# A change to a kernel

A Trainium2 kernel in raw Bass. Each change is traced through the code before it is run; then its result is given, and at the end why.

## The inputs

From the reference program:

~~~python
D_MODEL = 1024
BATCH = 1
SEQ = 256
DEPTH = 2
DEC_BATCH = 8
DEC_SEQ = 1
PAST_LEN = 2048
PAGE_SIZE = 128
POOL_WIDTH = D_MODEL // 2
POOL_WINDOWS = (2, 4, 8, 16)
POOL_GROUPS = len(POOL_WINDOWS)
POOL_GROUP_DIM = POOL_WIDTH // POOL_GROUPS
POOL_BUF = max(POOL_WINDOWS) - 1
RET_HEADS = 8
RET_HEAD_DIM = 64
RET_WIDTH = RET_HEADS * RET_HEAD_DIM
RET_CHUNK = 128
ROPE_THETA = 10000.0
MIX_WIDTH = POOL_WIDTH + RET_WIDTH
IN_WIDTH = POOL_WIDTH + 4 * RET_WIDTH
D_FF = 2816
N_EXPERTS = 8
TOP_K = 2
D_FF_EXPERT = 1408
N_DENSE = (DEPTH + 1) // 2
N_MOE = DEPTH // 2
PLE_DIM = 256
NORM_EPS = 1e-6
kernel_name = "hymba_pool_retention_moe_step"
_drawn_inputs = setup_inputs
def setup_inputs(seed: int = 0) -> dict:
    key = jax.random.key(seed)
    ks = jax.random.split(key, 24)
    f32 = jnp.float32
    nrm = lambda k, s, sc: jax.random.normal(k, s, f32) * sc
    return {
        "x_prompt": nrm(ks[0], (BATCH, SEQ, D_MODEL), 1.0),
        "x_sample": nrm(ks[1], (DEC_BATCH, DEC_SEQ, D_MODEL), 1.0),
        "state_pool": nrm(ks[2], (DEPTH, DEC_BATCH, POOL_BUF, POOL_WIDTH), 1.0),
        "state_ret": nrm(ks[3], (DEPTH, DEC_BATCH, RET_HEADS, RET_HEAD_DIM, RET_HEAD_DIM), 0.5),
        "p_prompt": nrm(ks[4], (DEPTH, BATCH, SEQ, PLE_DIM), 1.0),
        "p_sample": nrm(ks[5], (DEPTH, DEC_BATCH, DEC_SEQ, PLE_DIM), 1.0),
        "norm1": 1.0 + nrm(ks[6], (DEPTH, D_MODEL), 0.05),
        "w_in": nrm(ks[7], (DEPTH, D_MODEL, IN_WIDTH), D_MODEL ** -0.5),
        "w_pool": nrm(ks[8], (DEPTH, POOL_GROUPS, POOL_GROUP_DIM, POOL_GROUP_DIM), POOL_GROUP_DIM ** -0.5),
        "pool_scale": 1.0 + nrm(ks[9], (DEPTH, POOL_WIDTH), 0.1),
        "w_o": nrm(ks[10], (DEPTH, MIX_WIDTH, D_MODEL), MIX_WIDTH ** -0.5),
        "norm2": 1.0 + nrm(ks[11], (DEPTH, D_MODEL), 0.05),
        "ffn_w_gate": nrm(ks[12], (N_DENSE, D_MODEL, D_FF), D_MODEL ** -0.5),
        "ffn_w_up": nrm(ks[13], (N_DENSE, D_MODEL, D_FF), D_MODEL ** -0.5),
        "ffn_w_down": nrm(ks[14], (N_DENSE, D_FF, D_MODEL), D_FF ** -0.5),
        "moe_router": nrm(ks[15], (N_MOE, D_MODEL, N_EXPERTS), D_MODEL ** -0.5),
        "moe_w_gate": nrm(ks[16], (N_MOE, N_EXPERTS, D_MODEL, D_FF_EXPERT), D_MODEL ** -0.5),
        "moe_w_up": nrm(ks[17], (N_MOE, N_EXPERTS, D_MODEL, D_FF_EXPERT), D_MODEL ** -0.5),
        "moe_w_down": nrm(ks[18], (N_MOE, N_EXPERTS, D_FF_EXPERT, D_MODEL), D_FF_EXPERT ** -0.5),
        "w_ple": nrm(ks[19], (DEPTH, PLE_DIM, D_MODEL), PLE_DIM ** -0.5),
        "w_ple_gate": nrm(ks[20], (DEPTH, D_MODEL, D_MODEL), D_MODEL ** -0.5),
        "final_norm": 1.0 + nrm(ks[21], (D_MODEL,), 0.05),
    }
def setup_inputs(seed=0):
    import zlib
    import numpy as np
    out = dict(_drawn_inputs(seed))
    spreads = {}
    factors = {}
    for name, (base, spread) in spreads.items():
        noise = np.random.default_rng([zlib.crc32(name.encode()), seed]).standard_normal(out[name].shape)
        drawn = base * np.exp(spread * noise) if base else spread * noise
        out[name] = __import__('jax').numpy.asarray(drawn.astype(out[name].dtype))
    for name, factor in factors.items():
        out[name] = (out[name] * factor).astype(out[name].dtype)
    return out
~~~

## The kernel

This version passes the check below. Parts that the changes do not touch are left out, as marked.

~~~python
from contextlib import ExitStack
import numpy as np
import concourse.bass as bass
from concourse import mybir
F32 = mybir.dt.float32
F32R = mybir.dt.float32r
I32 = mybir.dt.int32
ALU = mybir.AluOpType
ACT = mybir.ActivationFunctionType
AX_X = mybir.AxisListType.X
P = 128
D = 1024
# ... lines 13 to 15 left out
T = NP + NS
# ... lines 17 to 48 left out
def constants():
    f = np.float32
    c = np.zeros((P, NCONST), f)
# ... lines 52 to 70 left out
    dec = np.zeros((P, 2, RC, CH), f)
# ... lines 72 to 83 left out
    wsel = np.zeros((NS * BUF, PC, NS), f)
# ... lines 85 to 136 left out
U_MIX, A_MIX, F_MIX = [0], [0], [0]
U_WO, U_FF, U_PLE, A_WO, A_FF, A_PLE, F_FF = [], [], [], [], [], [], []
for _l in range(DEPTH):
# ... lines 140 to 143 left out
    A_WO.append(A_MIX[_l] + 2 * len(W_IN))
    A_FF.append(A_WO[_l] + 2 * len(W_O))
    A_PLE.append(A_FF[_l] + (STEP_CHUNKS, 0)[_l])
    A_MIX.append(A_PLE[_l] + 2 * DC)
    F_FF.append(F_MIX[_l] + len(W_IN) + len(W_O))
    F_MIX.append(F_FF[_l] + (STEP_FULL, 0)[_l] + PLE_FULL)
N_UNITS = U_MIX[DEPTH]
PART_COLS = [(DC if kind != "down" else EC) * w * P for kind, _, w, _, _ in PART]
COLS, LOADS = [], []
def add_load(*cols):
    LOADS.append((len(COLS), len(cols)))
    COLS.extend(cols)
for _l in range(DEPTH):
    for _spec in W_IN + W_O:
        add_load(_spec[2] * _spec[4])
    if _l == 0:
        for _w in PART_COLS * 2:
            add_load(_w)
    else:
        for _kind, _e in PHASES:
            if _kind == "gu":
                for _ in range(DC):
                    add_load(FE, FE)
            else:
                for _f in range(0, EC, 2):
                    add_load(*[D] * min(2, EC - _f))
    for _spec in PLEU:
        add_load(_spec[2] * _spec[4])
assert len(COLS) == N_UNITS
def ring(sizes, room, fresh=-1):
    at, taken, out = 0, [], []
    for k, n in enumerate(sizes):
        if at + n > room or k == fresh:
            at = 0
        last = max((i for i, (a, b) in enumerate(taken) if a < at + n and at < b), default=-1)
        out.append((at, last))
        taken.append((at, at + n))
        at += n
    return out
LOW_RING = ring([sum(COLS[u:u + n]) for u, n in LOADS], LOW_COLS)
HIGH_AT, HIGH_LAST = zip(*ring(COLS, HIGH_COLS, U_FF[0] + PART_UNITS + 2 * GROUPS))
LOW_AT, LANDING, LOAD_AFTER = [], [], []
for _i, (_u, _n) in enumerate(LOADS):
    _at, _last = LOW_RING[_i]
    LOAD_AFTER.append(max(sum(LOADS[_last]) if _last >= 0 else 0, *LOAD_AFTER[-1:], 0))
    for _j in range(_n):
        LOW_AT.append(_at)
        LANDING.append(_i)
        _at += COLS[_u + _j]
    assert _i < LANDINGS or LOAD_AFTER[_i] >= sum(LOADS[_i - LANDINGS])
def split_table():
    out, first = {}, U_FF[1]
    for v in range(first + AHEAD, U_PLE[1] + AHEAD):
        u = max(HIGH_LAST[v] + 1, first)
        while sum(COLS[u:v]) > LOOK:
            u += 1
        out.setdefault(min(u, U_PLE[1] - 1), []).append(v)
    return out
SPLIT_AT = split_table()
def chunk_table():
    table, count = {}, 0
    def unit(u, chunks):
        nonlocal count
        for n in chunks[:-1]:
            count += 1
            table[n] = (False, count)
        table[chunks[-1]] = (True, u + 1)
    for l in range(DEPTH):
        for j in range(len(W_IN)):
            unit(U_MIX[l] + j, [A_MIX[l] + 2 * j, A_MIX[l] + 2 * j + 1])
        for j in range(len(W_O)):
            unit(U_WO[l] + j, [A_WO[l] + 2 * j, A_WO[l] + 2 * j + 1])
        assert count == F_FF[l]
        count += (STEP_FULL, 0)[l]
        unit(U_PLE[l], [A_PLE[l] + m for m in range(DC)])
        for j in range(4):
            unit(U_PLE[l] + 1 + j, [A_PLE[l] + 8 + 2 * j, A_PLE[l] + 9 + 2 * j])
    return table
CHUNK_FULL = chunk_table()
PARTS_AT = {0: 0, 1: 8, 2: 16, 3: 24, 5: 32}
SQUARES_AT = {1: 0, 3: 8, 4: 16, 6: 24}
GAIN = {0: 0, 1: 2, 3: 1}
# ... lines 226 to 233 stand in the diff
ROPE_AFTER = {4: 0, 5: 1}
LAST = (["norm2"], ["tr0", "tr2", "tr4", "lg", "tr1", "lt", "tr3", "tr5", "rt", "pos", "over"])
TOKEN_ORDER = (0, 2, 4, 1, 3, 5)
SIDE = {}
_at = 0
for _l in range(DEPTH):
    for _group in AFTER + [LAST[_l]]:
        for _s in _group:
            SIDE[_l, _s] = _at
            _at += 1
SIDE[DEPTH, "norm1"] = _at
SIDE_MOE = _at
HID_ORDER = ((0, 1, 2),) + ((2, 0, 1),) * (NE - 1)
PAIRS, STEPS_IN = NE // 2, DC // 2
VALS = NE + 2
BY_DMA = NE - 2
SPARE = T + CAP
GATHER_AFTER = {1: 0, 5: 1, 7: 2, 9: 3}
HID_AFTER = {3: (2, 0), 7: (1,)}
FIRST_GATHER_AFTER = {1: 2, 3: 3}
FIRST_RG_AFTER = 9
RG_AFTER = 10
FIRST_HID_AFTER = {2: 0, 3: 1, 4: 2}
SUM_AFTER = {11: (0, 1), 12: (2, 3), 13: (4, 5), 14: (6, 7)}
LAST_SCATTER_AFTER = {3: (0, 1), 5: (2, 3), 7: (4, 5), 9: (6, 7)}
def hid_turn(e, b):
    return 3 * e + HID_ORDER[e].index(b)
def hid_slot(e, f):
    return f if f < 8 else 8 + 3 * (e % 2) + f - 8
OVER_PE, OVER_DVE = 1 + EC + DC, 2 + EC + DC
def program(nc, t):
    with ExitStack() as ctx:
        at = [16512]
        def place(name, shape, dt=F32, offset=None):
            n = 4 * int(np.prod(shape[1:]))
            if offset is None:
                offset = at[0]
                at[0] += (n + 31) // 32 * 32
            return nc.alloc_sbuf_tensor_at(name, list(shape), dt, offset=offset)
        def sem(name):
            return ctx.enter_context(nc.semaphore(name))
        const = place("const", [P, NCONST])
        low_at = at[0]
        raw = place("raw", [P, LOW_COLS])
        wlo = place("wlo", [P, LOW_COLS], F32R, low_at)
        whi = place("whi", [P, HIGH_COLS], F32R)
        h = place("h", [P, DC, T])
        x_at, ple_at = at[0], at[0] + 8 * DC * T
        xh = place("xh", [P, DC, T], F32R)
        xl = place("xl", [P, DC, T], F32R)
        ph = place("ph", [P, 2, T], F32R)
        pl = place("pl", [P, 2, T], F32R)
        gains = place("gains", [P, 5, DC])
        pscale = place("pscale", [P, DEPTH, PC])
        ssum = place("ssum", [P, T])
        sq = place("sq", [P, 2, T])
        rstd = place("rstd", [P, T])
        hrow = place("hrow", [HEADS, RC, P])
        wr = place("wr", [P, DC, NE])
        arena = at[0]
        qk = place("qk", [P, 2, RC, T])
        first = place("first", [P, DC, T], F32, arena)
        wsum_at = at[0]
        wsum = place("wsum", [P, PC, PAD + T])
        v = place("v", [P, RC, T], F32, wsum_at)
        sg = place("sg", [P, RC, T])
        upad = place("upad", [P, PC, PAD + T])
        sbd = place("sbd", [P, RC, P])
        o = place("o", [P, RC, T])
        S = place("S", [P, NS, RC, HD])
        kv_at = at[0]
        vb = [place("vb0", [P, NS // 2, RC, HD], F32, ple_at), place("vb1", [P, NS // 2, RC, HD])]
        buf = place("buf", [NS * BUF, POOL_W])
        utail = place("utail", [BUF + NS, POOL_W], F32, at[0] - 4 * POOL_W)
        s2 = place("s2", [P, RC, HD])
        vs2 = place("vs2", [64, RC, HD])
        qm = place("qm", [P, NS, RC, 2])
        wpool = place("wpool", [P, PC, P])
        pin = place("pin", [P, 2, T])
        mix_at = at[0]
        mh = place("mh", [P, DC, T], F32R)
# ... lines 315 to 386 left out
        acc_full, acc_free = sem("acc_full"), sem("acc_free")
        side_full, side_free = sem("side_full"), sem("side_free")
        part_hi, part_lo, sq_ready, ss_added = sem("part_hi"), sem("part_lo"), sem("sq_ready"), sem("ss_added")
        std_ready = sem("std_ready")
        zeroed, cosed, roped, silu_g = sem("zeroed"), sem("cosed"), sem("roped"), sem("silu_g")
# ... lines 392 to 410 left out
        sum_clear, sum_added, sum_in = sem("sum_clear"), sem("sum_added"), sem("sum_in")
# ... lines 412 to 428 left out
        def h_final(eng, stage, m):
# ... lines 430 to 432 left out
            else:
# ... lines 434 to 440 left out
                eng.wait_ge(acc_free, first + m + 1)
# ... lines 442 to 451 left out
        summed = nc.dram_tensor("summed", [SPARE, D], F32, kind="Internal").ap()
# ... lines 453 to 540 left out
        def _(pe):
# ... lines 542 to 548 left out
            def chunk(at, n, u, k, w, m, xhi, xlo, row_ready=None):
                if at >= 4:
                    pe.wait_ge(acc_free, n - 3)
# ... lines 552 to 584 left out
            def two_chunks(u, n, xhi, xlo, before):
# ... lines 586 to 588 left out
                for first_row in (0, 4):
                    for c in range(2):
                        if first_row == 0:
                            pe.wait_ge(acc_free, n + c - 3)
# ... lines 593 to 599 left out
            def four_chunks(u, n, before, norm, norm_after):
                for first_row, rows in ((0, 6), (6, 2)):
                    for c in range(4):
                        if first_row == 0:
                            pe.wait_ge(lo_ready, u + c // 2 + 1)
                            pe.wait_ge(acc_free, n + c - 3)
# ... lines 606 to 654 left out
            def side_step(l, name):
# ... lines 656 to 674 left out
                elif name[:2] in ("kt", "vt"):
# ... lines 676 to 678 left out
                    else:
                        pe.wait_ge(acc_free, A_MIX[l] + 12)
# ... lines 681 to 683 left out
                elif name == "vs":
                    pe.wait_ge(const_in, 64)
                    pe.wait_ge(acc_free, A_MIX[l] + 12)
# ... lines 687 to 695 left out
                elif name == "win":
# ... lines 697 to 700 left out
                elif name in ("S1", "S2"):
                    blk = int(name == "S2")
                    pe.wait_ge(side_free, SIDE[l, "vt1"] + 1)
# ... lines 704 to 706 left out
                elif name in ("o0", "o1"):
# ... lines 708 to 710 left out
                    if blk:
                        pe.wait_ge(side_free, SIDE[l, "S1"] + 1)
# ... lines 713 to 722 left out
                elif name == "tail":
                    pe.wait_ge(acc_free, A_MIX[l] + 16)
# ... lines 725 to 870 left out
            def experts():
                pe.wait_ge(acc_free, A_FF[1])
# ... lines 873 to 955 left out
            for l in range(DEPTH):
                if l:
                    four_chunks(U_MIX[1], A_MIX[1], PARTS_AT[3], (1, "norm1"), 2)
                for j in range(10):
                    if j > 1:
                        unit_pair(U_MIX[l] + j, A_MIX[l] + 2 * j, xh, xl, between=l if j == 9 else None)
# ... lines 962 to 967 left out
                for first_row in (0, PC):
# ... lines 969 to 971 left out
                    for m in range(4):
# ... lines 973 to 977 left out
                        if first_row == 0:
                            pe.wait_ge(acc_free, n - 3)
# ... lines 980 to 994 left out
                if l:
                    for name in LAST[1][3:-1]:
                        if name == "pos":
                            pe.wait_ge(acc_free, A_FF[1])
# ... lines 999 to 1021 left out
        def _(act):
# ... lines 1023 to 1060 left out
            def gate(l, m):
# ... lines 1062 to 1065 left out
                act.activation(sgp[:, m % 2, :], bank[n % 4][:, 0:T], ACT.Sigmoid).then_inc(acc_free, 1)
# ... lines 1067 to 1071 left out
            def feed_forward():
                for half in range(2):
                    n = Count(half)
                    for i, (kind, c, w, a, _) in enumerate(PART):
# ... lines 1076 to 1078 left out
                        for m in range(w):
                            if kind == "gate":
                                act.wait_ge(acc_free, n.chunk + (a + m + 1))
                                act.activation(tg[:, m, :], tg[:, m, :], ACT.Silu).then_inc(silu_f, 1)
                            elif kind == "up":
                                act.wait_ge(acc_free, n.chunk + (a + m + 1))
# ... lines 1085 to 1116 left out
            def experts():
# ... lines 1118 to 1144 left out
                for m in range(DC + 3):
                    if m < DC:
                        chunk_full(act, A_PLE[1] + m)
                        act.activation(esb[1][:, m, :], bank[(A_PLE[1] + m) % 4][:, 0:T], ACT.Copy).then_inc(acc_free, 1)
# ... lines 1149 to 1170 left out
            for l in range(DEPTH):
                for j in range(10):
# ... lines 1173 to 1175 left out
                    if j >= 8:
                        for c in range(2 * (j - 8), 2 * (j - 8) + 2):
                            act.wait_ge(acc_free, A_MIX[l] + 16 + c + 1)
# ... lines 1179 to 1239 left out
                        finish_one(6, 2 * j)
                    gate(l, 2 * j + 1)
                    if j == 3:
                        act.activation(rstd[0:1, 0:1], rstd[0:1, 0:1], ACT.Sqrt)
                    if not (l and j >= 2):
                        finish_one(6 if l else 3, 2 * j)
                    finish_one(6 if l else 3, 2 * j + 1)
            norm(DEPTH, "norm1")
        @block.vector
        def _(dve):
            steps = 0
            def step(ins):
                nonlocal steps
                steps += 1
                ins.then_inc(dve_step, 1)
                dve.wait_ge(dve_step, steps)
            def lo(u):
                dve.wait_ge(hi_ready, u + 1)
                dve.tensor_tensor(unit_lo(u), unit_raw(u), unit_hi(u).bitcast(F32), ALU.subtract).then_inc(lo_ready, 1)
            def ahead(u):
                if u + AHEAD < N_UNITS:
                    lo(u + AHEAD)
            def finish(stage, m):
                n = PARTS_AT[stage] + m
                dve.wait_ge(part_hi, n + 1)
                if stage in GAIN:
                    dve.scalar_tensor_tensor(out=xl[:, m, :], in0=h[:, m, :], scalar=gains[:, GAIN[stage], m:m + 1],
                                             in1=xh[:, m, :].bitcast(F32), op0=ALU.mult,
                                             op1=ALU.subtract).then_inc(part_lo, 1)
                else:
                    dve.tensor_tensor(ml[:, m, :], h[:, m, :], mh[:, m, :].bitcast(F32), ALU.subtract).then_inc(part_lo, 1)
            def feed_forward():
                for half in range(2):
                    n = Count(half)
                    for i, (kind, c, w, a, full) in enumerate(PART):
                        lo(n.unit + i + AHEAD)
                        if i + half == 0:
                            side_step(0, "norm2")
                        for m in range(w):
                            if m < w - 1:
                                dve.wait_ge(acc_full, n.full + (full + 1))
                            else:
                                dve.wait_ge(unit_used, n.unit + (i + 1))
                            b = bank[(n.chunk + a + m) % 4][:, 0:T]
                            if kind == "gate":
                                dve.tensor_tensor(tg[:, m, :], b, rstd[:, :], ALU.mult).then_inc(acc_free, 1)
                            elif kind == "up":
                                dve.wait_ge(scaled_f, n.hidden + (c + m + 1))
                                dve.tensor_tensor(hv[:, m, :], b, tg[:, m, :], ALU.mult).then_inc(acc_free, 1)
                            else:
                                dve.tensor_tensor(h[:, c, :], h[:, c, :], b, ALU.add).then_inc(acc_free, 1)
                        if kind == "up":
                            for m in range(w):
                                dve.wait_ge(f_hi, n.hidden + (c + m + 1))
                                dve.tensor_tensor(fl[:, c + m, :], hv[:, m, :], fh[:, c + m, :].bitcast(F32),
                                                  ALU.subtract).then_inc(f_lo, 1)
            def side(l, name):
                dve.wait_ge(side_full, SIDE[l, name] + 1)
                return bank[side_bank(l, name)]
            def side_step(l, name):
                if name in ("norm1", "norm2"):
                    dve.wait_ge(std_ready, NORM_ORDER[l, name] + 1)
                    dve.reciprocal(rstd[:, :], rstd[:, :]).then_inc(side_free, 1)
                    dve.wait_ge(side_free, SIDE[l, name] + 1)
                    return
                b = side(l, name)
                if name[:2] == "kt":
                    last = dve.tensor_tensor(kz[:, int(name[2]), :].rearrange("p (a d) -> p a d", a=HEADS),
                                             b[:, :].rearrange("p (a d) -> p a d", a=HEADS),
                                             C("zeta").unsqueeze(2).to_broadcast([P, HEADS, HD]), ALU.mult)
                elif name[:2] == "vt":
                    last = dve.tensor_copy(vpad[:, int(name[2]), :, 0:3:2, :],
                                           b[:, :].rearrange("p (c a e) -> p c a e", c=RC, a=2))
                elif name == "vs":
                    dve.wait_ge(zeroed, 5 * (l + 1))
                    src = b[0:NS, :].rearrange("p (c a e) -> p c a e", c=RC, a=2)
                    dve.tensor_copy(vs2[0:NS, :, :], src[:, :, 0, :])
                    last = dve.tensor_copy(vs2[32:32 + NS, :, :], src[:, :, 1, :])
                elif name[:2] == "sc":
                    hp = int(name[3])
                    last = dve.tensor_tensor(sc[:, hp, :, :], b[:, :].rearrange("p (c n) -> p c n", c=RC),
                                             decay[:, hp, :, :], ALU.mult)
                elif name == "win":
                    last = dve.tensor_tensor(wsum[:, :, PAD + NP:], b[:, 0:PC * NS].rearrange("p (g s) -> p g s", g=PC),
                                             upad[:, :, PAD + NP:], ALU.add)
                elif name == "S1":
                    dve.wait_ge(zeroed, 5 * (l + 1))
                    for hp in range(2):
                        rows = slice(hp * HD, (hp + 1) * HD)
                        last = dve.tensor_copy(sbd[rows, :, rows], b[rows, :].rearrange("p (c n) -> p c n", c=RC)[:, :, rows])
                elif name == "S2":
                    dve.wait_ge(side_free, SIDE[l, "S1"] + 1)
                    for hp in range(2):
                        rows = slice(hp * HD, (hp + 1) * HD)
                        decay_c = C("gchunk")[rows, :].unsqueeze(2).to_broadcast([HD, RC, HD])
                        step(dve.tensor_tensor(s2[rows, :, :], sbd[rows, :, rows], decay_c, ALU.mult))
                        last = dve.tensor_tensor(s2[rows, :, :], s2[rows, :, :],
                                                 b[rows, :].rearrange("p (c n) -> p c n", c=RC)[:, :, rows], ALU.add)
                elif name in ("o0", "o1"):
                    a = int(name[1]) * CH
                    last = dve.tensor_copy(o[:, :, a:a + CH], b[:, :].rearrange("p (c n) -> p c n", c=RC))
                elif name == "qS":
                    src = b[0:HD, 0:2 * NS * RC].rearrange("p (s c a) -> p a c s", s=NS, c=RC)
                    dve.tensor_copy(o[0:HD, :, NP:T], src[:, 0, :, :])
                    last = dve.tensor_copy(o[HD:P, :, NP:T], src[:, 1, :, :])
                elif name == "tail":
                    last = dve.tensor_copy(utail[:, :], b[0:BUF + NS, :])
                elif name[:2] == "wp":
                    g = int(name[2])
                    dve.wait_ge(mix_hi, 8 * l + g + 1)
                    last = dve.scalar_tensor_tensor(out=ml[:, g, :], in0=b[:, 0:T], scalar=pscale[:, l, g:g + 1],
                                                    in1=mh[:, g, :].bitcast(F32), op0=ALU.mult, op1=ALU.subtract)
                elif name[:2] == "mu":
                    c = int(name[2])
                    if c == 0:
                        dve.wait_ge(side_free, SIDE[l, "qS"] + 1)
                    last = dve.tensor_tensor(oc[:, c, :], o[:, c, :], b[:, 0:T], ALU.subtract)
                elif name == "va":
                    dve.wait_ge(stdv_ready, l + 1)
                    last = dve.reciprocal(rvar[:, :], rvar[:, :])
                elif name[:2] == "rb":
                    c = int(name[2])
                    dve.wait_ge(og_ready, RC * l + c + 1)
                    dve.tensor_tensor(og[:, c, :], og[:, c, :], b[:, 0:T], ALU.mult).then_inc(side_free, 1)
                    if c:
                        mix_part(l, c - 1)
                    return
                last.then_inc(side_free, 1)
            def rope(l, a):
                qs = (sg, o)[a]
                dve.wait_ge(swapped[a], 64 * (l + 1))
                step(dve.tensor_tensor(qs[:, :, :], qs[:, :, :], C("sin").unsqueeze(1).to_broadcast([P, RC, T]), ALU.mult))
                dve.wait_ge(cosed, 2 * l + a + 1)
                dve.tensor_tensor(qk[:, a, :, :], qk[:, a, :, :], qs[:, :, :], ALU.add).then_inc(roped, 1)
            def mix_part(l, c):
                dve.wait_ge(mix_hi, 8 * l + PC + c + 1)
                dve.tensor_tensor(ml[:, PC + c, :], og[:, c, :], mh[:, PC + c, :].bitcast(F32),
                                  ALU.subtract).then_inc(mix_lo, 1)
            def z_chunk(l, c):
                n = A_MIX[l] + c
                chunk_full(dve, n)
                part, i = divmod(c, 4)
                dst = (qk[:, 0, i, :], qk[:, 1, i, :], v[:, i, :], upad[:, i, PAD:PAD + T], sg[:, i, :])[part]
                if part == 1:
                    dve.scalar_tensor_tensor(out=dst, in0=bank[n % 4][:, 0:T], scalar=float(HD) ** -0.5, in1=rstd[:, :],
                                             op0=ALU.mult, op1=ALU.mult).then_inc(acc_free, 1)
                else:
                    dve.tensor_tensor(dst, bank[n % 4][:, 0:T], rstd[:, :], ALU.mult).then_inc(acc_free, 1)
            def pool_diff(l, g):
                dve.wait_ge(wsummed, PC * l + g + 1)
                dve.wait_ge(side_free, SIDE[l, "win"] + 1)
                early = C("early").rearrange("p (g n) -> p g n", g=PC)[:, g, :]
                step(dve.tensor_tensor(wsum[:, g, PAD:2 * PAD], wsum[:, g, PAD:2 * PAD], early, ALU.mult))
                dve.scalar_tensor_tensor(out=wsum[:, g, PAD:], in0=wsum[:, g, PAD:], scalar=1.0 / WINDOWS[g],
                                         in1=upad[:, g, PAD:], op0=ALU.mult, op1=ALU.subtract).then_inc(d_ready, 1)
            def add_h(n, m):
                chunk_full(dve, n)
                dve.tensor_tensor(h[:, m, :], h[:, m, :], bank[n % 4][:, 0:T], ALU.add).then_inc(acc_free, 1)
            def gate_add(l, m):
                dve.wait_ge(acc_free, A_PLE[l] + 8 + m + 1)
                dve.tensor_tensor(esb[l][:, m, :], esb[l][:, m, :], sgp[:, m % 2, :], ALU.mult).then_inc(ge_ready, 1)
                dve.wait_ge(ge_ready, DC * l + m + 1)
                dve.tensor_tensor(h[:, m, :], h[:, m, :], esb[l][:, m, :], ALU.add).then_inc(gated, 1)
            def ple_out(l, m):
                n = A_PLE[l] + m
                chunk_full(dve, n)
                dve.tensor_copy(esb[l][:, m, :], bank[n % 4][:, 0:T]).then_inc(acc_free, 1)
# ... lines 1407 to 1603 left out
            for l in range(DEPTH):
# ... lines 1605 to 1627 left out
                for j in range(4):
                    if l and j < 3:
                        ahead(U_WO[l] + j)
                    for m in (2 * j, 2 * j + 1):
# ... lines 1632 to 1634 left out
                        if l:
                            dve.wait_ge(acc_free, A_WO[1] + m + 1)
# ... lines 1637 to 1685 left out
        def _(pool):
# ... lines 1687 to 1718 left out
            def add_rows(e):
                pool.wait_ge(rows_ready, (1, 3, 5)[e // 2])
                pool.wait_ge(y_hi, 2 * e + 2)
                pool.wait_ge(sum_added if e else sum_clear, 16 * max(e, 1))
                pool.indirect_dma_start(summed[:, :], bass.IndirectOffsetOnAxis(to_row[0:CAP, e // 2 % 2, e % 2:e % 2 + 1], 0),
                                        ys[e % 2][0:CAP, :], None, compute_op=ALU.add).then_inc(sum_added, 16)
            def experts():
# ... lines 1726 to 1737 left out
                for j, w in BLK:
                    pool.dma_start(xt[0:w, j, :], summed[j * P:j * P + w, :]).then_inc(sum_in, 16)
# ... lines 1740 to 1749 left out
            for l in range(DEPTH):
# ... lines 1751 to 1759 left out
                for a in range(2):
                    pool.wait_ge(acc_free, A_MIX[l] + 4 * a + 4)
                    qs = (sg, o)[a]
                    for row in range(0, P, 32):
                        other = row + 32 if row % HD == 0 else row - 32
                        pool.dma_start(qs[row:row + 32, :, :].rearrange("p c n -> p (c n)"),
                                       qk[other:other + 32, a, :, :].rearrange("p c n -> p (c n)")).then_inc(swapped[a], 16)
                    if a == 1:
                        pool.dma_start(S[:, :, :, :], t["state_ret"][l]).then_inc(layer_in, 16)
                        pool.dma_start(buf[:, :], t["state_pool"][l].rearrange("s r w -> (s r) w")).then_inc(layer_in, 16)
                        pool.dma_start(wpool[:, :, :], t["w_pool"][l]).then_inc(layer_in, 16)
                        pool.dma_start(pin[:, :, :], t["p"][:, l, :, :]).then_inc(layer_in, 16)
                        pool.dma_start(t["new_pool_sample"][l][:, 0:BUF - 1, :], t["state_pool"][l][:, 1:BUF, :]).then_inc(pool_kept, 16)
                for a in range(2):
                    pool.wait_ge(swapped[a], 64 * (l + 1))
                    pool.tensor_tensor(qk[:, a, :, :], qk[:, a, :, :], C("cos").unsqueeze(1).to_broadcast([P, RC, T]),
                                       ALU.mult).then_inc(cosed, 1)
                pool.wait_ge(roped, 2 * l + 1)
                pool.wait_ge(zeroed, 5 * (l + 1))
                pool.wait_ge(cosed, 2 * (l + 1))
                for a in range(2):
                    rows = slice(a * HD, (a + 1) * HD)
                    pool.tensor_copy(qm[rows, :, :, a], qk[rows, 0, :, NP:T].rearrange("p c s -> p s c")).then_inc(qm_ready, 1)
                    pool.wait_ge(qm_ready, 2 * l + a + 1)
                pool.wait_ge(layer_in, 64 * (l + 1))
                pool.tensor_tensor(S[:, :, :, :], S[:, :, :, :],
                                   C("gamma").unsqueeze(1).unsqueeze(3).to_broadcast([P, NS, RC, HD]),
                                   ALU.mult).then_inc(s_decayed, 1)
                pool.wait_ge(side_free, SIDE[l, "vs"] + 1)
                for a in range(2):
                    pool.dma_start(v_rows[a], vs2[32 * a:32 * a + NS, :, :].rearrange("p c e -> p (c e)")).then_inc(v_out, 16)
                pool.wait_ge(v_out, 32 * (l + 1))
                for half in range(2):
                    for a in range(2):
                        pool.dma_start(vb[half][a * HD:(a + 1) * HD, :, :, :].rearrange("p s c e -> p (s c e)"),
                                       v_rows[a, 4 * half:4 * half + 4].rearrange("s x -> (s x)").partition_broadcast(HD)
                                       ).then_inc(vb_in[half], 16)
                pool.wait_ge(side_full, SIDE[l, "vt1"] + 1)
                wtmp = sq[:, :, :].rearrange("p a n -> p (a n)")
                pool.wait_ge(acc_free, A_MIX[l] + 16)
                for g in range(PC):
                    src, width = upad[:, g, :], 1
                    to_tmp = g % 2 == 1
                    while width < WINDOWS[g]:
                        dst = wtmp if to_tmp else wsum[:, g, :]
                        a = 2 * width - 1
                        ins = pool.tensor_tensor(dst[:, a:PAD + NP], src[:, a:PAD + NP], src[:, a - width:PAD + NP - width],
                                                 ALU.add)
                        width *= 2
                        if width == WINDOWS[g]:
                            ins.then_inc(wsummed, 1)
                            pool.wait_ge(wsummed, PC * l + g + 1)
                        else:
                            step(ins)
                        src, to_tmp = dst, not to_tmp
                pool.wait_ge(s_decayed, l + 1)
                for half in range(2):
                    own = slice(4 * half, 4 * half + 4)
                    pool.wait_ge(vb_in[half], 32 * (l + 1))
                    pool.tensor_tensor(vb[half][:, :, :, :], vb[half][:, :, :, :],
                                       qk[:, 1, :, NP + 4 * half:NP + 4 * half + 4].rearrange("p c s -> p s c")
                                       .unsqueeze(3).to_broadcast([P, 4, RC, HD]), ALU.mult).then_inc(kv_ready, 1)
                    pool.wait_ge(kv_ready, 2 * l + half + 1)
                    pool.tensor_tensor(S[:, own, :, :], S[:, own, :, :], vb[half][:, :, :, :], ALU.add).then_inc(s_ready, 1)
                pool.wait_ge(side_free, SIDE[l, "S2"] + 1)
                pool.dma_start(t["new_ret_prompt"][l, 0].rearrange("(c a) d e -> (a d) c e", a=2), s2[:, :, :]).then_inc(state_out, 16)
                pool.wait_ge(s_ready, 2 * (l + 1))
                pool.dma_start(t["new_ret_sample"][l], S[:, :, :, :]).then_inc(state_out, 16)
                pool.wait_ge(side_free, SIDE[l, "tail"] + 1)
                pool.dma_start(t["new_pool_prompt"][l, 0], utail[0:BUF, :]).then_inc(state_out, 16)
                pool.dma_start(t["new_pool_sample"][l][:, BUF - 1, :], utail[BUF:BUF + NS, :]).then_inc(state_out, 16)
                for c in range(RC):
                    pool.wait_ge(side_free, SIDE[l, f"mu{c}"] + 1)
                    pool.wait_ge(silu_g, RC * (l + 1))
                    pool.tensor_tensor(og[:, c, :], oc[:, c, :], sg[:, c, :], ALU.mult).then_inc(og_ready, 1)
                if l:
                    pool.wait_ge(state_out, 128)
                    pool.wait_ge(ple_lo, 2)
                    pool.memset(xth[:, 2, :].bitcast(F32), 0.0).then_inc(moe_zeroed, 1)
                    pool.memset(xtl[:, 2, :].bitcast(F32), 0.0).then_inc(moe_zeroed, 1)
                    pool.memset(onesr[:, :].bitcast(F32), 1.0).then_inc(moe_zeroed, 1)
# ... lines 1841 to 1849 stand in the diff
                    experts()
                for m in range(DC - 2 * l):
                    add_square(6 if l else 3, m)
            pool.wait_ge(pool_kept, 32)
            pool.wait_ge(state_out, 128)
_OUTS = {"y": [P, DC, T], "new_pool_prompt": [DEPTH, 1, BUF, POOL_W],
         "new_ret_prompt": [DEPTH, 1, HEADS, HD, HD], "new_pool_sample": [DEPTH, NS, BUF, POOL_W],
         "new_ret_sample": [DEPTH, P, NS, RC, HD]}
def kernel(**inputs):
    import concourse.bacc as bacc
    from concourse.bass_utils import run_bass_kernel_spmd
    a = {k: np.asarray(v) for k, v in inputs.items()}
    def columns(prompt, sample, width):
        x = np.concatenate([prompt.reshape(-1, width), sample.reshape(-1, width)])
        return np.ascontiguousarray(x.T.reshape(width // P, P, -1).transpose(1, 0, 2))
    def by_partition(rows):
        return np.ascontiguousarray(rows.reshape(rows.shape[0], -1, P).transpose(2, 0, 1))
    def units(w, cols):
        n, rows, width = w.shape
        w = w.reshape(n, rows // P, P, width // cols, cols)
        return np.ascontiguousarray(w.transpose(0, 2, 3, 1, 4).reshape(n, P, -1))
    arrays = {
        "x": columns(a["x_prompt"], a["x_sample"], D),
        "p": np.ascontiguousarray(np.stack([columns(a["p_prompt"][l], a["p_sample"][l], PLE) for l in range(DEPTH)], 1)),
        "gains": by_partition(np.concatenate([a["norm1"], a["norm2"], a["final_norm"][None]])),
        "pscale": by_partition(a["pool_scale"]),
        "const": constants(),
        "hrow": head_rows(),
        "trow": token_row(),
        "zeros": np.zeros((T, D), np.float32),
    }
    for name in ("w_in", "w_o", "w_ple_gate"):
        arrays[name] = units(a[name], 256)
    arrays["w_ple"] = units(a["w_ple"], D)
    arrays["ffn_w_down"] = units(a["ffn_w_down"][0].reshape(2, FE, D), P)
    for name in ("ffn_w_gate", "ffn_w_up"):
        halves = a[name][0].reshape(D, 2, FE).transpose(1, 0, 2)
        arrays[name] = np.concatenate([units(halves[:, :, :-P], 2 * P), units(halves[:, :, -P:], P)], 2)
    for name in ("moe_w_gate", "moe_w_up", "moe_w_down"):
        arrays[name] = np.ascontiguousarray(a[name])
    q = W_IN[0][3]
    arrays["w_in_rows"] = np.ascontiguousarray(a["w_in"][0][:, q:q + 3 * 256])
    arrays["moe_router"] = units(a["moe_router"], NE).reshape(P, DC, NE)
    arrays["state_pool"] = np.ascontiguousarray(a["state_pool"])
    arrays["state_ret"] = np.ascontiguousarray(
        a["state_ret"].reshape(DEPTH, NS, RC, 2, HD, HD).transpose(0, 3, 4, 1, 2, 5).reshape(DEPTH, P, NS, RC, HD))
    arrays["w_pool"] = np.ascontiguousarray(a["w_pool"].transpose(0, 2, 1, 3))
    nc = bacc.Bacc("TRN2", target_bir_lowering=False, num_devices=1)
    t = {k: nc.dram_tensor(f"in_{k}", list(x.shape), F32, kind="ExternalInput").ap() for k, x in arrays.items()}
    t |= {k: nc.dram_tensor(f"out_{k}", s, F32, kind="ExternalOutput").ap() for k, s in _OUTS.items()}
    program(nc, t)
    got = run_bass_kernel_spmd(nc, [{f"in_{k}": x for k, x in arrays.items()}], core_ids=[0]).results[0]
    y = got["out_y"].transpose(2, 1, 0).reshape(T, D)
    return (y[:NP].reshape(1, NP, D), y[NP:].reshape(NS, 1, D), got["out_new_pool_prompt"],
            got["out_new_ret_prompt"], got["out_new_pool_sample"],
            got["out_new_ret_sample"].reshape(DEPTH, 2, HD, NS, RC, HD).transpose(0, 3, 4, 1, 2, 5)
            .reshape(DEPTH, NS, HEADS, HD, HD))
~~~

## The check

Each version is built for the chip and then run in the instruction-level simulator with its race detector on. The run must end, and the outputs must be finite and agree with the reference within bounds. A version can fail by a data race, a semaphore race, a deadlock, NaN or inf, wrong values, a read of memory that it has not written, or a refusal by the build. The simulator fills memory that was never written with NaN and refuses most reads of bytes that still belong to an earlier tile.

## Change 1, to the kernel above

~~~diff
--- before.py
+++ after.py
@@ -226,8 +226,8 @@
 NORM_STAGE = {(0, "norm2"): 1, (1, "norm1"): 3, (2, "norm1"): 6}
 NORM_ORDER = {(0, "norm1"): 0} | {k: i + 1 for i, k in enumerate(NORM_STAGE)}
 AFTER = [["norm1"], [], [], [], [], [],
-         ["vs", "vt0", "vt1", "sc00", "sc01"],
-         ["o0", "kt0", "kt1", "sc10", "sc11"],
+         ["vs", "vt0", "vt1", "sc00"],
+         ["sc01", "kt0", "kt1", "sc10", "o0", "sc11"],
          ["S1", "S2", "win", "tail", "o1"],
          ["qS", "wp0", "wp1", "wp2", "wp3"] + [f"mu{c}" for c in range(RC)],
          ["va"] + [f"rb{c}" for c in range(RC)]]
@@ -1841,9 +1841,9 @@
                     pool.memset(r["lg"][:, :, :], 0.0).then_inc(moe_zeroed, 1)
                     pool.memset(rs[:, :], 1.0).then_inc(moe_zeroed, 1)
                     pool.dma_start(trow[:, :], t["trow"]).then_inc(trow_in, 16)
-                    pool.dma_start(summed[0:T, :], t["zeros"]).then_inc(sum_clear, 16)
                 square_sum(4 if l else 1)
                 if l == 0:
+                    pool.dma_start(summed[0:T, :], t["zeros"]).then_inc(sum_clear, 16)
                     pool.wait_ge(side_free, SIDE[0, "norm2"] + 1)
                     feed_forward()
                 else:
~~~

### Trace

1. The hunks, in order.
 - AFTER, entry 6: loses "sc01".
 - AFTER, entry 7: becomes sc01, kt0, kt1, sc10, o0, sc11. It was o0, kt0, kt1, sc10, sc11. This alters SIDE indices, side PSUM bank turns and counts on side_full/side_free, and touches buffers sc, kz and o.
 - Pool: the DMA of zeros into summed[0:T], which increments sum_clear by 16, moves from the `if l:` body to `if l == 0:` after square_sum.

2. SIDE numbers for layer 0 start with norm1 = 0, and entries 1 to 5 are empty.
 - Before: vs 1, vt0 2, vt1 3, sc00 4, sc01 5, o0 6, kt0 7, kt1 8, sc10 9, sc11 10.
 - After: vs 1, vt0 2, vt1 3, sc00 4, sc01 5, kt0 6, kt1 7, sc10 8, o0 9, sc11 10.
 - S1 is 11 in both, so every later index of layer 0 is unchanged, and layer 1, where the same AFTER is used, gets the same reordering. Ten names are still served by ten increments, so no total shifts and no deadlock follows from the count.

3. Do the named waits keep their meaning? The waits on SIDE[l,"vs"] and SIDE[l,"vt1"] name entries whose numbers did not move. "S1", "S2", "tail" and "win" are also unmoved. The DVE step for each name other than norm1 and norm2 waits `side_full, SIDE[l, name] + 1`, which follows the new order provided both engines walk AFTER. The walking loops and side_bank are left out. These printed waits hold.

4. Is sc01 late for o0? It is number 5 and o0 is number 9, so it is still issued earlier on both engines. The exact o0 waits are in omitted lines. Order alone gives no fault here.

5. Does kt0/kt1 ahead of o0 disturb anything? They write kz[:, 0] and kz[:, 1], while o0's evacuation writes o[:, :, 0:128]. S1 and S2 follow all of them as before. Nothing printed makes o0 use kz. The buffers are distinct by name, though the placement of kz is left out.

6. What does sc10 overwrite? The DVE branch is `hp = int(name[3])`, then `sc[:, hp, :, :]` is written from b times decay[:, hp]. The third character of the name, the chunk, does not index sc. Tabulated:
 - sc00 writes sc[:, 0]
 - sc01 writes sc[:, 1]
 - sc10 writes sc[:, 0]
 - sc11 writes sc[:, 1]
 The buffer therefore holds one chunk's scores for both head halves. o0 takes chunk 0 (`a = int(name[1]) * CH`) and needs sc00 and sc01; o1 needs sc10 and sc11.

7. In the old order PE issued o0 (6) before sc10's matmuls (9). DVE's sc10 waits side_full >= 10, and matmuls complete in program order as the Trainium skill's TensorE page states. o0's reads of sc[:, 0] were therefore finished before the overwrite. That was the protection, and no printed wait in the sc branch adds another.

8. New order: PE issues sc10's matmuls (8), side_full reaches 9, then PE goes on to o0 (9). DVE, on side_full >= 9, overwrites sc[:, 0] with chunk 1's scores. Does any DVE line wait for o0 first? The sc branch has only `dve.wait_ge(side_full, SIDE[l, name] + 1)`, satisfied by sc10 itself. The write is not held for o0.

9. Does PE hold o0 behind the overwrite? If it waits only for chunk 0's scores, side_free >= SIDE[l,"sc01"] + 1 = 6, its reads of sc[:, 0] run beside DVE's write: unordered read and write. A bank-reuse wait at two or more side banks would demand at most kt1's release (8), not sc10's (9). If an omitted wait did demand 9, the accesses would be ordered but o0 would multiply chunk 1 scores of the first half with chunk 0 values, giving finite wrong values. Either way chunk 0 cannot be protected: DVE's write follows only sc10's matmul, which PE issued before o0.

10. sc11 (10) writes sc[:, 1] after o0 (9) on PE, so half 1 remains sound. The fault is limited to sc[:, 0] and repeats in layer 1, where the same AFTER is used.

11. Moved DMA: it runs once, at l = 0, so sum_clear still ends at 16. add_rows(0) waits `sum_clear` at 16 before its accumulate, and the xt loads from summed sit in experts() at l = 1. No printed layer 0 line touches summed, and the Pool neighbours square_sum and feed_forward use other storage. This hunk closes at the add_rows wait.

12. Forecast: the sc[:, 0] overwrite by sc10 before o0 is the finding. With a wait naming chunk 0's scores, the race detector meets an unordered DVE write against PE reads. Wrong values are the alternative if PE's hidden wait covers sc10. The race is ranked first.

Verdict before the run: it fails with a data race (chance of passing: 3 in 100).

### Result

The version failed with a data race.

~~~text
RaceCondition: Single-core race (core 0)
WRITE(sc_87) without proper synchronization with prior op READ(sc_87) which is PE instruction #421, but this WRITE is only synchronized with PE instructions through #420.
Prior Instruction I-1182 :  PE Matmult wait:S[zeroed]>=5 out=[dt.float32@bank5_set:[[512, 128], [1, 128]]] in=[dt.float32@sc_87_set:[[1024, 128], [1, 128]], dt.float32@vpad_86_set:[[1536, 128], [1, 128]]] start_tensor_calc=True stop_tensor_calc=False tile_size=(128, 128) tile_position=(0, 0) 
Current Instruction I-9029 : DVE TensorTensor wait:S[side_full]>=9 out=[dt.float32@sc_87_set:[[1024, 128], [1, 512]]] in=[dt.float32@bank4_set:[[512, 128], [1, 512]], dt.float32@const_49_set+1048:[[2838, 128], [1, 512]]] op=AluOpType.mult  update:S[side_free]++1
~~~

## Trying a fix

Step 8 found this: I-9029 is DVE's sc10 write of sc[:, 0] after side_full >= 9; I-1182, PE #421, is the late o0 read. The DVE wait covers PE only through #420. Numbering o0 before sc10 restores both engines' order and retains the moves of sc01, kt0 and kt1.

~~~diff
--- before.py
+++ after.py
@@ -228,5 +228,5 @@
 AFTER = [["norm1"], [], [], [], [], [],
          ["vs", "vt0", "vt1", "sc00"],
-         ["sc01", "kt0", "kt1", "sc10", "o0", "sc11"],
+         ["sc01", "kt0", "kt1", "o0", "sc10", "sc11"],
          ["S1", "S2", "win", "tail", "o1"],
          ["qS", "wp0", "wp1", "wp2", "wp3"] + [f"mu{c}" for c in range(RC)],
~~~

In layer 0, o0 becomes 8 and sc10 becomes 9. DVE's sc10 then waits for side_full >= 10, after o0's matmuls; sc11 follows too. S1 stays at 11, and layer 1 gets the same order. The remaining risk is a left-out PE wait or bank rule that relied on o0 directly following sc01, or a user of summed hidden behind the first fault. Neither looks likely, so a pass is expected. Chance of passing: 90 in 100.

The patched version passed the check.

The run confirms that numbering `o0` before `sc10` removes the reported race and that the check then passes; the patched version was not run on a chip. The patch cures the fault by real order. It gives up only the placing of `sc10` ahead of `o0`. Calling the read `o0`'s rests on left-out PE lines. The moved zeros DMA passed only together with the rest.

## Why change 1 failed

The rule comes from the code: `sc` has one slot per half, shared by both chunks, so the wait before an overwrite must cover the last reader of the old scores. `sc10`'s own count covers that reader only if `o0` is issued earlier, as it was before the change. The fault could occur on a chip: the Trainium skill's overview says that engines synchronise only through semaphores, so `o0` could read chunk 1 scores (not run).

The trace in hindsight. Step 8 decided it, and steps 6 and 7 supplied the shared slot and the old protection; all three hold. Step 9 rested on left-out PE lines. The message settles its doubt, since the read is unordered with the write, so the wrong-values alternative was not what was met. Step 3 relied on unseen walking loops, and steps 4 and 5 on unseen `o0` waits and buffer placement. Step 10's claim that the fault repeats in layer 1 was not shown by the failing run. The moved zeros DMA, closed in step 11, is not named by the message, and the patched version passed with it in place.

To carry over. When steps that share a buffer are reordered, find which index the buffer really has, and check that the wait before each overwrite covers the last reader of the old contents, not only the producer of the new ones.
